# Finer-grained weight splits around the FFN loop and its tail, and a new order for the last head mixes on the Vector engine

A Trainium2 kernel in raw Bass, reviewed for correctness before it was run.

## The reference

~~~python
import math
import jax, jax.numpy as jnp
from jax import lax
import numpy as np
D_MODEL = 1024
BATCH = 1
SEQ = 256
DEPTH = 2
CHUNK = 64
N_PREV_CHUNKS = 8
BAND = CHUNK * (N_PREV_CHUNKS + 1)
MAX_REL = 128
HEAD_DIM = 64
MIX_WIDTH = D_MODEL
D_SB = MIX_WIDTH // 2
D_CA = MIX_WIDTH - D_SB
H_SB = D_SB // HEAD_DIM
H_CA = D_CA // HEAD_DIM
SB_QBLOCK = 128
D_FF = int(round(8 * D_MODEL / 3 / 256)) * 256
FFN_RESIDUAL = 0.5
ALPHA = (2 * DEPTH) ** 0.25
BETA_INIT = (8 * DEPTH) ** -0.25
LN_EPS = 1e-5
RMS_EPS = 1e-6
kernel_name = "hybrid_stickbreak_chunkattn_macaron_deepnorm"
def layer_norm(x, g, b):
    xf = x.astype(jnp.float32)
    mu = jnp.mean(xf, axis=-1, keepdims=True)
    xc = xf - mu
    var = jnp.mean(xc * xc, axis=-1, keepdims=True)
    y = xc * lax.rsqrt(var + LN_EPS) * g.astype(jnp.float32) + b.astype(jnp.float32)
    return y.astype(x.dtype)
def swiglu(x, w_gate, w_up, w_down):
    return (jax.nn.silu(x @ w_gate) * (x @ w_up)) @ w_down
def head_rmsnorm(o, g):
    of = o.astype(jnp.float32)
    of = of * lax.rsqrt(jnp.mean(of * of, axis=-1, keepdims=True) + RMS_EPS)
    b, s, h, d = o.shape
    return (of.reshape(b, s, h * d) * g.astype(jnp.float32)).astype(o.dtype)
def stick_breaking_attention(q, k, v):
    seq = q.shape[2]
    scale = 1.0 / math.sqrt(q.shape[-1])
    outs = []
    for i in range(seq // SB_QBLOCK):
        q0 = i * SB_QBLOCK
        q1 = q0 + SB_QBLOCK
        qi = q[:, :, q0:q1]
        kp = k[:, :, :q1]
        vp = v[:, :, :q1]
        z = jnp.einsum('bhqd,bhkd->bhqk', qi, kp).astype(jnp.float32) * scale
        t_pos = q0 + jnp.arange(SB_QBLOCK)[:, None]
        s_pos = jnp.arange(q1)[None, :]
        causal = s_pos < t_pos
        log_keep = jnp.where(causal, jax.nn.log_sigmoid(-z), 0.0)
        log_surv = lax.cumsum(log_keep, axis=3, reverse=True) - log_keep
        w = jnp.where(causal, jnp.exp(jax.nn.log_sigmoid(z) + log_surv), 0.0)
        outs.append(jnp.einsum('bhqk,bhkd->bhqd', w.astype(v.dtype), vp))
    return jnp.concatenate(outs, axis=2)
def chunked_rel_attention(q, k, v, rel_bias):
    b, seq, h, d = q.shape
    n_chunks = seq // CHUNK
    pad = N_PREV_CHUNKS * CHUNK
    scale = 1.0 / math.sqrt(d)
    k_pad = jnp.pad(k, ((0, 0), (pad, 0), (0, 0), (0, 0)))
    v_pad = jnp.pad(v, ((0, 0), (pad, 0), (0, 0), (0, 0)))
    qi = jnp.arange(CHUNK)[:, None]
    kj = jnp.arange(BAND)[None, :]
    rel = qi + pad - kj
    bias = rel_bias[:, jnp.clip(rel, -MAX_REL, MAX_REL) + MAX_REL].astype(jnp.float32)
    neg = jnp.finfo(jnp.float32).min
    def one_chunk(c):
        start = c * CHUNK
        qc = lax.dynamic_slice_in_dim(q, start, CHUNK, axis=1)
        kc = lax.dynamic_slice_in_dim(k_pad, start, BAND, axis=1)
        vc = lax.dynamic_slice_in_dim(v_pad, start, BAND, axis=1)
        sc = jnp.einsum('bqhd,bkhd->bhqk', qc, kc).astype(jnp.float32) * scale + bias
        valid = (start - pad + jnp.arange(BAND)) >= 0
        sc = jnp.where(valid[None, None, None, :], sc, neg)
        p = jax.nn.softmax(sc, axis=-1).astype(v.dtype)
        return jnp.einsum('bhqk,bkhd->bqhd', p, vc)
    out = lax.map(one_chunk, jnp.arange(n_chunks))
    return jnp.moveaxis(out, 0, 1).reshape(b, seq, h, d)
def setup_inputs(seed: int = 0) -> dict:
    key = jax.random.key(seed)
    ks = jax.random.split(key, 32)
    f32 = jnp.float32
    L, D, F = DEPTH, D_MODEL, D_FF
    std_d = D ** -0.5
    std_f = F ** -0.5
    def nrm(k, shape, std):
        return jax.random.normal(k, shape, f32) * std
    def gain(k, shape):
        return 1.0 + 0.02 * jax.random.normal(k, shape, f32)
    x = jax.random.normal(ks[0], (BATCH, SEQ, D), f32)
    w_in = jnp.concatenate([
        nrm(ks[1], (L, D, D_SB), std_d),
        nrm(ks[2], (L, D, D_SB), std_d),
        nrm(ks[3], (L, D, D_SB), std_d * BETA_INIT),
        nrm(ks[4], (L, D, D_CA), std_d),
        nrm(ks[5], (L, D, D_CA), std_d),
        nrm(ks[6], (L, D, D_CA), std_d * BETA_INIT),
    ], axis=-1)
    return {
        "x": x,
        "ffn1_w_gate": nrm(ks[7], (L, D, F), std_d),
        "ffn1_w_up": nrm(ks[8], (L, D, F), std_d),
        "ffn1_w_down": nrm(ks[9], (L, F, D), std_f * BETA_INIT),
        "ln1_g": gain(ks[10], (L, D)),
        "ln1_b": 0.02 * jax.random.normal(ks[11], (L, D), f32),
        "w_in": w_in,
        "rel_bias": 0.1 * jax.random.normal(ks[12], (L, H_CA, 2 * MAX_REL + 1), f32),
        "sb_out_g": gain(ks[13], (L, D_SB)),
        "ca_out_g": gain(ks[14], (L, D_CA)),
        "w_out": nrm(ks[15], (L, MIX_WIDTH, D), MIX_WIDTH ** -0.5 * BETA_INIT),
        "ln2_g": gain(ks[16], (L, D)),
        "ln2_b": 0.02 * jax.random.normal(ks[17], (L, D), f32),
        "ffn2_w_gate": nrm(ks[18], (L, D, F), std_d),
        "ffn2_w_up": nrm(ks[19], (L, D, F), std_d),
        "ffn2_w_down": nrm(ks[20], (L, F, D), std_f * BETA_INIT),
        "ln3_g": gain(ks[21], (L, D)),
        "ln3_b": 0.02 * jax.random.normal(ks[22], (L, D), f32),
    }
def reference(x, ffn1_w_gate, ffn1_w_up, ffn1_w_down, ln1_g, ln1_b, w_in, rel_bias,
              sb_out_g, ca_out_g, w_out, ln2_g, ln2_b, ffn2_w_gate, ffn2_w_up,
              ffn2_w_down, ln3_g, ln3_b):
    b, seq, _ = x.shape
    cuts = [D_SB, 2 * D_SB, 3 * D_SB, 3 * D_SB + D_CA, 3 * D_SB + 2 * D_CA]
    for l in range(DEPTH):
        x = layer_norm(ALPHA * x + FFN_RESIDUAL * swiglu(x, ffn1_w_gate[l], ffn1_w_up[l], ffn1_w_down[l]),
                       ln1_g[l], ln1_b[l])
        h = x @ w_in[l]
        qa, ka, va, qb, kb, vb = jnp.split(h, cuts, axis=-1)
        to_bhsd = lambda t, nh: t.reshape(b, seq, nh, HEAD_DIM).transpose(0, 2, 1, 3)
        oa = stick_breaking_attention(to_bhsd(qa, H_SB), to_bhsd(ka, H_SB), to_bhsd(va, H_SB))
        oa = oa.transpose(0, 2, 1, 3)
        to_bshd = lambda t, nh: t.reshape(b, seq, nh, HEAD_DIM)
        ob = chunked_rel_attention(to_bshd(qb, H_CA), to_bshd(kb, H_CA), to_bshd(vb, H_CA), rel_bias[l])
        mixed = jnp.concatenate([head_rmsnorm(oa, sb_out_g[l]), head_rmsnorm(ob, ca_out_g[l])], axis=-1)
        x = layer_norm(ALPHA * x + mixed @ w_out[l], ln2_g[l], ln2_b[l])
        x = layer_norm(ALPHA * x + FFN_RESIDUAL * swiglu(x, ffn2_w_gate[l], ffn2_w_up[l], ffn2_w_down[l]),
                       ln3_g[l], ln3_b[l])
    return x
_drawn_inputs = setup_inputs
def setup_inputs(seed=0):
    import zlib
    import numpy as np
    out = dict(_drawn_inputs(seed))
    spreads = {}
    factors = {}
    for name, (base, spread) in spreads.items():
        noise = np.random.default_rng([zlib.crc32(name.encode()), seed]).standard_normal(out[name].shape)
        drawn = base * np.exp(spread * noise) if base else spread * noise
        out[name] = __import__('jax').numpy.asarray(drawn.astype(out[name].dtype))
    for name, factor in factors.items():
        out[name] = (out[name] * factor).astype(out[name].dtype)
    return out
~~~

## The kernel before

This version passed the check below.

Parts that the change does not touch are left out, as marked.

~~~python
from contextlib import ExitStack
import numpy as np
import concourse.bass as bass
from concourse import mybir
ALU = mybir.AluOpType
ACT = mybir.ActivationFunctionType
F32 = mybir.dt.float32
F32R = mybir.dt.float32r
AX_X = mybir.AxisListType.X
P = 128
D = 1024
T = 256
DEPTH = 2
F = 2816
HD = 64
HEADS = 8
MAX_REL = 128
BAND = 2 * MAX_REL + P
KC = D // P
FP = F // (2 * P)
UW = 2048
LN_EPS = 1e-5
RMS_EPS = 1e-6
ALPHA = float((2 * DEPTH) ** 0.25)
QSCALE = 1.0 / 8.0
NEG = -3.0e38
FFN_UNITS = 3 * FP
WIN_UNITS = 12
WOUT_UNITS = 4
UNITS = 2 * FFN_UNITS + WIN_UNITS + WOUT_UNITS
SLOT_AT = (UW, 2 * UW, 0, 3 * UW)
# ... lines 32 to 35 left out
SF = FP - 2
STRASSEN = {1: (5, 6), 2: (2, 1), 3: (6, 3), 4: (0, 2), 5: (1, 0), 6: (4, 5), 7: (3, 4)}
ATT0 = FFN_UNITS
FFN_BASE = (0, FFN_UNITS + WIN_UNITS + WOUT_UNITS)
# ... lines 40 to 48 left out
LN_MEAN, LN_STEPS = 3, 8
SLOT, FILLED, PER_LAYER = unit_slots()
W_OUT_AT = (0, 3, 2, 1)
W_IN_AT = (3, 0, 2, 1, 0, 3, 2, 1, 0, 3, 2, 1)
W_IN = [(kind, part, half) for kind, part in (("q", 0), ("k", 0), ("q", 1), ("k", 1), ("v", 0), ("v", 1))
        for half in range(2)]
EVEN, ODD = (0, 2, 4, 6), (1, 3, 5, 7)
SB_BANKS = [(1, EVEN), (1, ODD), (0, EVEN[:2]), (0, ODD[:2]), (0, EVEN[2:]), (0, ODD[2:])]
SB_LATER = {2: 0, 3: 1, 4: 0, 5: 1}
SP_AT = (0, 1, 2, 3, 2, 3)
CA_BANKS = [(0, EVEN), (0, ODD), (1, EVEN[:2]), (1, ODD[:2]), (1, EVEN[2:]), (1, ODD[2:])]
# ... lines 60 to 67 left out
def trunk(nc, x_in, first_in, stream, ln_gb, mix_g, rel_band, out):
    ctx = ExitStack()
    with ctx:
        def sb(name, shape, dt=F32):
            return ctx.enter_context(nc.sbuf_tensor(name, shape, dt))
        def flat(tile):
            return tile[:, :, :].rearrange("p a b -> p (a b)")
        def sem(name):
            return ctx.enter_context(nc.semaphore(name))
# ... lines 77 to 90 left out
        SP_HI = [flat(h_hi)[:, 0:512], flat(hl_hi), sp_hi[:, 0, :], sp_hi[:, 1, :]]
        SP_LO = [flat(h_lo)[:, 0:512], flat(hl_lo), sp_lo[:, 0, :], sp_lo[:, 1, :]]
# ... lines 93 to 116 left out
        bank = [ctx.enter_context(nc.psum_tensor(f"bank{i}", [P, 512], F32)) for i in range(8)]
        Y = [[bank[4], bank[5]], [bank[6], bank[7]]]
        M = {k: bank[k] for k in range(1, 8)}
        FFN_Y = [[M[7], M[5]], [M[2], M[6]]]
        Z = [bank[2], bank[3], bank[4], bank[5], bank[2], bank[3]]
        S = [bank[6], bank[7]]
        refine = [sg, spare]
        SS = [bank[2], bank[3]]
        O = [[bank[4], bank[5]], [bank[0], bank[1]]]
        raw_ready = [sem(f"raw_ready{s}") for s in range(3)]
        half_ready = sem("half_ready")
        hi_ready = sem("hi_ready")
        lo_ready = sem("lo_ready")
        unit_used = sem("unit_used")
        x_loaded = sem("x_loaded")
        chunk_ready = [sem(f"chunk_ready{q}") for q in range(6)]
        x_chunk_hi = sem("x_chunk_hi")
        x_chunk_lo = sem("x_chunk_lo")
        g1_half_ready = sem("g1_half_ready")
        first_hi = sem("first_hi")
        first_lo = sem("first_lo")
        consts = sem("consts")
        pool_steps = sem("pool_steps")
        xn_done = sem("xn_done")
        xt_done = sem("xt_done")
        xhi_done = sem("xhi_done")
# ... lines 143 to 224 left out
        HALVES = [slice(0, UW // 2), slice(UW // 2, UW)]
        CHUNKS = ((0, 1), (1, 2), (2, 3), (3, 4), (4, 6), (6, 8))
# ... lines 227 to 235 left out
        FIRST_HI = 2 * (len(CHUNKS) - 1)
        FIRST_LO = 2 * len(CHUNKS)
# ... lines 238 to 341 left out
        def _(act):
# ... lines 343 to 399 left out
            def ffn(l, f):
# ... lines 401 to 418 left out
                if r < 0:
                    for half, c in enumerate(HALVES):
                        act.wait_ge((g1_half_ready, raw_ready[2])[half], 16)
                        nc.scalar.activation(w_hi[:, at(2, c)], raw[:, 2, c],
                                             ACT.Copy).then_inc((first_hi, hi_ready)[half], 1)
                    silu(0, 0)
                    for half, c in enumerate(HALVES):
                        act.wait_ge((half_ready, raw_ready[0])[half], 16)
                        nc.scalar.activation(w_hi[:, at(0, c)], raw[:, 0, c],
                                             ACT.Copy).then_inc((first_hi, hi_ready)[half], 1)
                    high_h(0)
                    first_unit_hi()
                    split_differences_hi(l, f, 0)
                    silu(1, 2)
                else:
# ... lines 434 to 439 left out
                    nc.scalar.activation(h_pair, bank[6][:, :].rearrange("p (c b t) -> p c b t", c=2, b=2),
                                         ACT.Copy).then_inc(hf_done, 1)
                    split_differences_hi(l, f, 0)
                    act.wait_ge(row_h_done, 2 * (2 * l + f))
# ... lines 444 to 447 left out
                if r < 0:
                    act.wait_ge(consts, 10)
                    nc.scalar.activation(neg_r[:, :, :], table[:, 1:4, :], ACT.Copy).then_inc(neg_ready, 1)
                def step(j):
                    act.wait_ge(unit_used, used(l, base + 3 * j + 1))
                    split_last_parts_hi(l, f, j)
                    act.wait_ge(hf_done, it(l, f, j) + 1)
                    silu(j + 1, 3 * j + 2)
                def copy_up(j, c):
                    act.wait_ge(*((unit_used, used(l, base + 3 * j)) if c else
                                  (up_first, (2 * l + f) * (SF - 1) + j - 1)))
                    nc.scalar.activation(ez[:, c, :], bank[0][:, :], ACT.Copy).then_inc(up_copied, 1)
                def next_gate(j):
                    split_hi(l, base + 3 * j + 5, 2, first[2] + 1 + j)
                def next_unit(j, gate=True):
                    if gate:
                        next_gate(j)
                    act.wait_ge(raw_ready[1], loaded(l, 1, first[1] + 2 + j))
                    act.wait_ge(pure_used, (2 * l + f) * (SF - 1) + j + 1)
                    split_pure_hi()
# ... lines 468 to 473 left out
                    split_hi(l, base + 3 * j + 6, 0, first[0] + 2 + j)
                    act.wait_ge(unit_used, used(l, base + 3 * j + 4))
                    high_h(j + 1)
                act.sem_inc(up_copied, 2)
# ... lines 478 to 482 left out
                next_gate(SF - 1)
                copy_up(SF, 0)
                copy_up(SF, 1)
                split_hi(l, base + 3 * SF + 3, 0, first[0] + 1 + SF)
                act.wait_ge(unit_used, used(l, base + 3 * SF + 1))
                act.wait_ge(hf_done, it(l, f, SF) + 1)
                nc.scalar.activation(h_hi[:, 0:4, :].rearrange("p (c b) t -> p c b t", c=2), h_pair,
                                     ACT.Copy).then_inc(hhi_done, 1)
                split_hi(l, base + 3 * SF + 4, 1, first[1] + 1 + SF)
                silu(FP - 1, 3 * SF + 2)
                split_hi(l, base + 3 * SF + 5, 2, first[2] + 1 + SF)
                if r < 3 * DEPTH - 2:
                    split_hi(l, base + FFN_UNITS, 0, first[0] + FP, into=3, after=base + 3 * SF + 1)
                act.wait_ge(hf_done, it(l, f, FP - 1) + 1)
                nc.scalar.activation(hl_hi[:, :, :].rearrange("p c (b t) -> p c b t", b=2), h_pair,
                                     ACT.Copy).then_inc(hhi_done, 1)
                if r < 3 * DEPTH - 2:
                    split_second_hi(l, first[1] + FP, base + 3 * SF + 3, 0)
                nc.scalar.preload_act_table_set("natural_log_exp_and_others")
            def evacuate(l, a):
                kind, part, half = W_IN[a]
                two = bank[a % 2][:, :].rearrange("p (c t) -> p c t", c=2)
                act.wait_ge(unit_used, used(l, ATT0 + a))
                if kind == "q":
                    nc.scalar.activation(qT[:, 4 * part + 2 * half:4 * part + 2 * half + 2, :], two,
                                         ACT.Copy, scale=QSCALE).then_inc(unit_evac, 1)
                else:
                    nc.scalar.activation(kT[:, 4 * part + 2 * half:4 * part + 2 * half + 2, :], two,
                                         ACT.Copy).then_inc(unit_evac, 1)
            def evacuate_v(l, part, tb):
                act.wait_ge(*((unit_used, used(l, ATT0 + 9 + 2 * part)) if tb else (v_block, 2 * l + part + 1)))
                if part == 1 and tb == 1:
                    nc.scalar.activation(v[:, 1, 512:768], bank[1][:, 0:256], ACT.Copy).then_inc(v_last, 1)
                    nc.scalar.activation(v[:, 1, 768:1024], bank[1][:, 256:512], ACT.Copy).then_inc(unit_evac, 1)
                else:
                    nc.scalar.activation(v[:, tb, 512 * part:512 * part + 512], bank[tb][:, :],
                                         ACT.Copy).then_inc(unit_evac, 1)
            def log_keep(l, b):
                e = ez[:, b % 2, :]
# ... lines 522 to 529 left out
            def softplus_hi(l, b):
# ... lines 531 to 533 left out
                nc.scalar.activation(by_head(SP_HI[SP_AT[b]], SB_BANKS[b][1]), sb_view(stick_t, b),
                                     ACT.Copy).then_inc(sp_hi_done, 1)
            def weights(l, b):
                act.wait_ge(c_done, l * 6 + (b + 1))
# ... lines 538 to 554 left out
            def square_hi(l, part, i):
                act.wait_ge(sq_done, l * 4 + (2 * part + i + 1))
                nc.scalar.activation(SP_HI[i], ez[:, i, :], ACT.Copy).then_inc(sq_hi_done, 1)
            def head_rstd(l, part, i):
                g = l * 4 + (2 * part + i)
# ... lines 560 to 565 left out
            def turned(l, b):
                act.wait_ge(x_done, l * 6 + (b + 1))
                nc.scalar.activation(ca_view(soft_t, b), by_head(S[b % 2], CA_BANKS[b][1]),
                                     ACT.Copy).then_inc(pt_done, 1)
            def mixed_hi(l, part, i):
                act.wait_ge(unit_used, used(l, ATT0 + WIN_UNITS - 1))
                act.wait_ge(mix_done, l * 4 + (2 * part + i + 1))
                c = slice(4 * part + 2 * i, 4 * part + 2 * i + 2)
                nc.scalar.activation(xT_hi[:, c, :], qT[:, c, :], ACT.Copy).then_inc(mhi_done, 1)
            def attention(l):
# ... lines 576 to 584 left out
                for tb in range(2):
                    act.wait_ge(q_turned, 2 * l + tb + 1)
                    nc.scalar.activation(qT[:, 0:4, tb * P:(tb + 1) * P],
                                         bank[6 + tb][:, :].rearrange("p (c t) -> p c t", c=4),
                                         ACT.Copy).then_inc(unit_evac, 1)
                w_in_hi(l, 5)
                for a in range(2, 4):
# ... lines 592 to 645 left out
            for q in range(len(CHUNKS)):
                act.wait_ge(chunk_ready[q], 16)
                nc.scalar.activation(xT_hi[:, CHUNKS[q][0]:CHUNKS[q][1], :], x_chunk(q),
                                     ACT.Copy).then_inc(x_chunk_hi, 1)
                for s in range(2):
                    nc.scalar.activation(w_hi[:, at(s, w_chunk(q))], chunk_part(q, 1 + s),
                                         ACT.Copy).then_inc(hi_ready if q == len(CHUNKS) - 1 else first_hi, 1)
            for l in range(DEPTH):
                ffn(l, 0)
                after_ln(l, 0)
                attention(l)
                after_ln(l, 1)
                ffn(l, 1)
                after_ln(l, 2)
        @block.vector
        def _(dve):
            def split_lo(l, rel, slot):
                dve.wait_ge(hi_ready, l * UNITS + (rel + 1))
                nc.vector.tensor_tensor(w_lo[:, at(slot)], raw[:, slot, :], w_hi[:, at(slot)].bitcast(F32),
                                        ALU.subtract).then_inc(lo_ready, 1)
            def split_lo_into(l, rel, slot, into):
                dve.wait_ge(hi_ready, l * UNITS + (rel + 1))
                nc.vector.tensor_tensor(w_lo[:, at(into)], raw[:, slot, :], w_hi[:, at(into)].bitcast(F32),
                                        ALU.subtract).then_inc(lo_ready, 1)
            def weight_differences(l, f, j, filled):
                dve.wait_ge(raw_ready[1], loaded(l, 1, filled))
                dve.wait_ge(lo_ready, split(l, FFN_BASE[f] + 3 * j + 1))
                r = raw[:, 1, :].rearrange("p (c d) -> p c d", c=2)
                nc.vector.tensor_tensor(wsum[:, 0:1024], r[:, 1, :], r[:, 0, :], ALU.subtract).then_inc(wsum_done, 1)
            def weight_additions():
                r = raw[:, 1, :].rearrange("p (c d) -> p c d", c=2)
                nc.vector.tensor_tensor(wsum[:, 1024:2048].rearrange("p (c d) -> p c d", c=2),
                                        r[:, :, 0:512], r[:, :, 512:1024], ALU.add).then_inc(wsum_done, 1)
# ... lines 679 to 683 left out
            def split_pure_lo(l, f, j):
                c = at(1, seven(0, 2))
                dve.wait_ge(hi_part, 2 * strassen(l, f, j) + 1)
                nc.vector.tensor_tensor(w_lo[:, c], raw[:, 1, 512:1536], w_hi[:, c].bitcast(F32),
                                        ALU.subtract).then_inc(lo_part, 1)
            def split_differences_lo(l, f, j):
                c = at(1, seven(2, 2))
                dve.wait_ge(hi_part, 2 * strassen(l, f, j) + 2)
                nc.vector.tensor_tensor(w_lo[:, c], wsum[:, 0:1024], w_hi[:, c].bitcast(F32),
                                        ALU.subtract).then_inc(lo_part, 1)
            def split_last_parts_lo(l, rel):
                c = at(1, seven(4, 3))
                dve.wait_ge(hi_ready, l * UNITS + (rel + 1))
                nc.vector.tensor_tensor(w_lo[:, c], wsum[:, 1024:2560], w_hi[:, c].bitcast(F32),
                                        ALU.subtract).then_inc(lo_ready, 1)
            def split_half_lo(half, slot=0, into=0):
                c = HALVES[half]
                nc.vector.tensor_tensor(w_lo[:, at(into, c)], raw[:, slot, c], w_hi[:, at(into, c)].bitcast(F32),
                                        ALU.subtract).then_inc((first_lo, lo_ready)[half], 1)
            def split_second_lo(l, p, rel, into, halves=(0, 1)):
                for half in halves:
                    dve.wait_ge(*((hi_ready, l * UNITS + (rel + 1)) if half else
                                  (first_hi, phase(l, p) + FIRST_HI + 2)))
                    split_half_lo(half, 1, into)
            def w_out_lo(l, i):
                split_lo_into(l, ATT0 + WIN_UNITS + i, SLOT[ATT0 + WIN_UNITS + i], W_OUT_AT[i])
            def x_lo(count, groups):
                for g in groups:
                    tb, half = divmod(g, 2)
                    dve.wait_ge(xhi_done, (count - 1) * 4 + (g + 1))
                    part = slice(4 * half, 4 * half + 4), slice(tb * P, (tb + 1) * P)
                    nc.vector.tensor_tensor(xT_lo[:, part[0], part[1]],
                                            bank[g][:, :].rearrange("p (c t) -> p c t", c=4),
                                            xT_hi[:, part[0], part[1]].bitcast(F32),
                                            ALU.subtract).then_inc(xlo_done, 1)
            def layer_norm(l, p):
                dve.wait_ge(xn_done, phase(l, p) * 4 + 4)
# ... lines 721 to 728 left out
                for tb in range(2):
                    n = phase(l, p) * 2 + tb
                    k = [0]
                    def done(ins):
                        k[0] += 1
                        ins.then_inc(ln_step, 1)
                    def after(count):
                        dve.wait_ge(ln_step, n * LN_STEPS + count)
                    for half, cols in enumerate(halves):
# ... lines 738 to 766 left out
                    dve.wait_ge(rstd_done, n + 1)
                    y = lt[:, tb, 1:2]
                    done(nc.vector.tensor_scalar(lt[:, tb, 3:4], y, y, lt[:, tb, 2:3], ALU.mult, ALU.mult))
                    after(k[0])
                    done(nc.vector.tensor_scalar(lt[:, tb, 4:5], lt[:, tb, 3:4], 1.5, y, ALU.add, ALU.mult))
                    assert k[0] == LN_STEPS
                    after(k[0])
                    for half in range(2):
                        if half == 1 and more:
                            x_lo(phase(l, p + 1), (1,))
                        if tb == 1 or not final:
                            normalised(tb, half)
                    if p != 1 and not final and tb == 0:
                        split_second_lo(l, p + 1, FFN_BASE[p // 2] + FFN_UNITS + 1, 0, (1,))
                if not final:
                    x_lo(phase(l, p + 1), (2, 3))
            def gather(l, f, half_of):
                n = 2 * l + f
                def add(count, tb, half, m, op, first=False, after=0):
                    cols = slice(512 * half, 512 * half + 512)
                    dve.wait_ge(m_done, n * 5 + count)
                    if after:
                        dve.wait_ge(m_read, n * 8 + after)
                    nc.vector.scalar_tensor_tensor(out=xn[:, tb, cols], in0=xn[:, tb, cols],
                                                   scalar=ALPHA if first else 1.0, in1=M[m][:, :],
                                                   op0=ALU.mult, op1=op).then_inc(m_read, 1)
# ... lines 793 to 804 left out
            def ffn(l, f):
                base = FFN_BASE[f]
                def gated(j, rel, source, first=False):
                    if not first:
                        dve.wait_ge(hlo_done, it(l, f, j))
                    dve.wait_ge(silu_done, it(l, f, j) + 1)
                    dve.wait_ge(unit_used, used(l, base + rel))
                    four = "p (c b t) -> p c b t"
                    nc.vector.scalar_tensor_tensor(out=h_pair, in0=sg.rearrange(four, c=2, b=2), scalar=0.5,
# ... lines 814 to 835 left out
                def low_h(j):
                    dve.wait_ge(hhi_done, it(l, f, j) + 1)
                    nc.vector.tensor_tensor(h_lo[:, :, :], hs[:, 1:8, :], h_hi[:, :, :].bitcast(F32),
                                            ALU.subtract).then_inc(hlo_done, 1)
                def gated_rows(r, tb):
                    dve.wait_ge(*((silu_done, it(l, f, 0) + 1) if tb else (row_silu, r + 1)))
# ... lines 842 to 846 left out
                if r < 0:
                    for half in range(2):
                        dve.wait_ge(*((hi_ready, 3) if half else (first_hi, FIRST_HI + 1)))
                        split_half_lo(half, 2, 2)
                    gated(0, 1, bank[7], first=True)
                    h_sums(0)
                    for half in range(2):
                        dve.wait_ge(*((hi_ready, 4) if half else (first_hi, FIRST_HI + 2)))
                        split_half_lo(half)
                    weight_sums(l, f, 0, FILLED[base + 1] + 1)
# ... lines 857 to 870 left out
                for j in range(1):
                    split_last_parts_lo(l, base + 3 * j + 4)
                    if j == 0 and r < 0:
                        gated(j + 1, 3 * j + 3, bank[6])
                        split_lo(l, base + 3 * j + 5, 2)
                        weight_sums(l, f, j + 1, FILLED[base + 1] + 2 + j)
                    elif j == 0:
                        split_lo(l, base + 3 * j + 5, 2)
                        gated(j + 1, 3 * j + 3, bank[7])
                        weight_sums(l, f, j + 1, FILLED[base + 1] + 2 + j)
                    h_sums(j + 1)
                    split_pure_lo(l, f, j + 1)
                    if r < 0:
                        low_h(j + 1)
                        split_lo(l, base + 3 * j + 6, 0)
                        split_differences_lo(l, f, j + 1)
                    else:
                        split_differences_lo(l, f, j + 1)
                        low_h(j + 1)
                        split_lo(l, base + 3 * j + 6, 0)
                with dve.Fori(1, SF - 1) as j:
                    split_last_parts_lo(l, base + 3 * j + 4)
                    weight_sums(l, f, j + 1, FILLED[base + 1] + 2 + j)
                    split_pure_lo(l, f, j + 1)
                    split_lo(l, base + 3 * j + 5, 2)
                    up_sum(j + 1, 0)
                    split_differences_lo(l, f, j + 1)
                    up_sum(j + 1, 1)
                    h_sums(j + 1)
                    split_lo(l, base + 3 * j + 6, 0)
                    low_h(j + 1)
                split_last_parts_lo(l, base + 3 * SF + 1)
                split_lo(l, base + 3 * SF + 2, 2)
                gather(l, f, 0)
                up_sum(SF, 0)
                gather(l, f, 1)
                up_sum(SF, 1)
                gather(l, f, 2)
                split_lo(l, base + 3 * SF + 3, 0)
                dve.wait_ge(hhi_done, it(l, f, SF) + 1)
                nc.vector.tensor_tensor(h_lo[:, 0:4, :].rearrange("p (c b) t -> p c b t", c=2), h_pair,
                                        h_hi[:, 0:4, :].bitcast(F32).rearrange("p (c b) t -> p c b t", c=2),
                                        ALU.subtract).then_inc(hlo_done, 1)
                split_lo(l, base + 3 * SF + 4, 1)
                split_lo(l, base + 3 * SF + 5, 2)
                last = 2 * l + f == 2 * DEPTH - 1
                gated(FP - 1, 3 * SF + 3, bank[4])
                if not last:
                    dve.wait_ge(hi_ready, l * UNITS + (base + FFN_UNITS + 1))
                    c = at(3, HALVES[0])
                    nc.vector.tensor_tensor(w_lo[:, c], raw[:, 0, HALVES[0]], w_hi[:, c].bitcast(F32), ALU.subtract)
                dve.wait_ge(hhi_done, it(l, f, FP - 1) + 1)
                nc.vector.tensor_tensor(hl_lo[:, :, :].rearrange("p c (b t) -> p c b t", b=2), h_pair,
                                        hl_hi[:, :, :].bitcast(F32).rearrange("p c (b t) -> p c b t", b=2),
                                        ALU.subtract).then_inc(hlo_done, 1)
                if not last:
                    c = at(3, HALVES[1])
                    nc.vector.tensor_tensor(w_lo[:, c], raw[:, 0, HALVES[1]], w_hi[:, c].bitcast(F32),
                                            ALU.subtract).then_inc(lo_ready, 1)
                    split_second_lo(l, 2 * f + 1, base + FFN_UNITS + 1, 0, (0,))
            def w_in_lo(l, a):
                split_lo_into(l, ATT0 + a, SLOT[ATT0 + a], W_IN_AT[a])
            def softplus(l, b):
                dve.wait_ge(lz_done, l * 6 + (b + 1))
                nc.vector.scalar_tensor_tensor(out=sb_view(stick_t, b), in0=by_head(Z[b], SB_BANKS[b][1]),
                                               scalar=0.0, in1=by_head(ez[:, b % 2, :], SB_BANKS[b][1]),
                                               op0=ALU.max, op1=ALU.add).then_inc(sp_done, 1)
            def softplus_lo(l, b):
                heads = SB_BANKS[b][1]
                dve.wait_ge(sp_hi_done, l * 6 + (b + 1))
                nc.vector.tensor_tensor(by_head(SP_LO[SP_AT[b]], heads), sb_view(stick_t, b),
                                        by_head(SP_HI[SP_AT[b]], heads).bitcast(F32),
                                        ALU.subtract).then_inc(sp_lo_done, 1)
            def score_sum(l, b):
                qb, heads = CA_BANKS[b]
# ... lines 946 to 970 left out
            def square_lo(l, part, i):
                dve.wait_ge(sq_hi_done, l * 4 + (2 * part + i + 1))
                nc.vector.tensor_tensor(SP_LO[i], ez[:, i, :], SP_HI[i].bitcast(F32),
                                        ALU.subtract).then_inc(sq_lo_done, 1)
            def mix_rstd(l, part, i):
                g = l * 4 + (2 * part + i)
                y2, y = refine[i], ez[:, i, :]
# ... lines 978 to 983 left out
                nc.vector.scalar_tensor_tensor(out=y, in0=y2, scalar=-3.0, in1=y,
                                               op0=ALU.add, op1=ALU.mult).then_inc(newton, 1)
            def mix_heads(l, part, i):
                g = l * 4 + (2 * part + i)
                dve.wait_ge(newton, 2 * g + 2)
# ... lines 989 to 994 left out
            def mixed_lo(l, part, i):
                dve.wait_ge(mhi_done, l * 4 + (2 * part + i + 1))
                c = slice(4 * part + 2 * i, 4 * part + 2 * i + 2)
                nc.vector.tensor_tensor(xT_lo[:, c, :], qT[:, c, :], xT_hi[:, c, :].bitcast(F32),
                                        ALU.subtract).then_inc(mlo_done, 1)
            def attention(l):
                for a in range(2, 7):
# ... lines 1002 to 1036 left out
                w_out_lo(l, 1)
                turned(l, 3)
                mix_rstd(l, 0, 0)
                mix_heads(l, 0, 0)
                mix_rstd(l, 0, 1)
                mixed_lo(l, 0, 0)
                mix_heads(l, 0, 1)
                w_out_lo(l, 2)
                square_lo(l, 1, 0)
                square_lo(l, 1, 1)
                mixed_lo(l, 0, 1)
                w_out_lo(l, 3)
                for i in range(2):
                    mix_rstd(l, 1, i)
                    mix_heads(l, 1, i)
                mixed_lo(l, 1, 0)
                mixed_lo(l, 1, 1)
                split_lo_into(l, FFN_BASE[1], 0, 0)
                split_second_lo(l, 2, FFN_BASE[1] + 1, 3)
            for q in range(len(CHUNKS)):
                k = slice(CHUNKS[q][0], CHUNKS[q][1])
                dve.wait_ge(x_chunk_hi, q + 1)
                nc.vector.tensor_tensor(xT_lo[:, k, :], x_chunk(q), xT_hi[:, k, :].bitcast(F32),
                                        ALU.subtract).then_inc(x_chunk_lo, 1)
                for s in range(2):
                    c = at(s, w_chunk(q))
                    last = q == len(CHUNKS) - 1
                    dve.wait_ge(*((hi_ready, s + 1) if last else (first_hi, 2 * q + s + 1)))
                    nc.vector.tensor_tensor(w_lo[:, c], chunk_part(q, 1 + s), w_hi[:, c].bitcast(F32),
                                            ALU.subtract).then_inc(first_lo, 1)
            for l in range(DEPTH):
                ffn(l, 0)
# ... lines 1069 to 1074 left out
        def _(pe):
            def three(o, w, x, start, stop, again=False):
                nc.tensor.matmul(o, w[0], x[0], start=start, stop=False, skip_group_check=again)
                nc.tensor.matmul(o, w[0], x[1], start=False, stop=False, skip_group_check=again)
                return nc.tensor.matmul(o, w[1], x[0], start=False, stop=stop, skip_group_check=again)
            def columns(l, rel, slot, out_bank, halves=(0, 1)):
                pe.wait_ge(lo_ready, split(l, rel))
                for c in halves:
                    for kc in range(KC):
# ... lines 1084 to 1086 left out
                if halves[-1] == 1:
                    last.then_inc(unit_used, 1)
                return last
            def value_rows(l, part, tb, half):
                a = 8 + 2 * part
                if half == 0:
                    pe.wait_ge(unit_evac, l * WIN_UNITS + (a + tb - 1))
                    pe.wait_ge(lo_ready, split(l, ATT0 + a + 1))
                t = slice(tb * P, (tb + 1) * P)
                c0 = UW if part == 0 else 0
# ... lines 1097 to 1102 left out
                if half == 1:
                    last.then_inc(*((unit_used, 2) if tb else (v_block, 1)))
            def down(slot, hi, lo, c0, tbs, start=False, stop=False, halves=(0, 1), turn=None):
                for tb in tbs:
                    for half in halves:
# ... lines 1108 to 1132 left out
            def row_products(l, rel, tb, count, turn=None):
# ... lines 1134 to 1136 left out
                def product(x, part, kc, start=False, stop=False):
                    return plain(o, x[:, kc, t], w[part][:, :, kc * 256:(kc + 1) * 256], start, stop)
                pe.wait_ge(hi_ready, l * UNITS + (rel + 2))
                for half in range(2):
                    pe.wait_ge(xhi_done, (count - 1) * 4 + (2 * tb + half + 1))
                    for kc in range(4 * half, 4 * half + 4):
                        product(xT_hi, 0, kc, start=kc == 0)
                pe.wait_ge(lo_ready, split(l, rel + 1))
                for kc in range(KC):
                    product(xT_hi, 1, kc)
# ... lines 1147 to 1155 left out
                else:
                    last.then_inc(unit_used, 2)
            def first_pair(l, rel, count, units):
                turn_x(0, count, 1)
# ... lines 1160 to 1162 left out
            def first_three(l):
                def products(slot, into, kcs, w, x):
                    for c in range(2):
                        for kc in kcs:
# ... lines 1167 to 1170 left out
                    return last
                def all_three(slot, into, kcs, x_lo_at, w_lo_at):
                    products(slot, into, kcs, w_hi, xT_hi)
                    if x_lo_at:
# ... lines 1175 to 1178 left out
                for q, (k0, k1) in enumerate(CHUNKS):
                    pe.wait_ge(x_chunk_hi, q + 1)
                    final = q == len(CHUNKS) - 1
                    for s, into in ((0, bank[0]), (1, bank[7])):
                        pe.wait_ge(*((hi_ready, s + 1) if final else (first_hi, 2 * q + s + 1)))
                        last = all_three(s, into, range(k0, k1), 0 if s else q + 1,
                                         (first_lo, 2 * q + s + 1))
                        if final:
                            last.then_inc(unit_used, 1)
                pe.wait_ge(silu_done, it(l, 0, 0) + 1)
                for half in range(2):
                    pe.wait_ge(*((hi_ready, 3) if half else (first_hi, FIRST_HI + 1)))
                    last = all_three(2, bank[0], range(4 * half, 4 * half + 4), 0,
                                     (lo_ready, split(0, 2)) if half else (first_lo, FIRST_LO + 1))
                last.then_inc(unit_used, 1)
            def fill(count):
                for i in range(count):
# ... lines 1196 to 1198 left out
            def last_used(n, units):
                pe.wait_ge(y_done, n * 4 + 4)
                pe.sem_inc(unit_used, units)
            def ffn(l, f, count):
                base = FFN_BASE[f]
                def gate(j):
                    pe.wait_ge(silu_done, it(l, f, j) + 1)
                    pe.wait_ge(up_copied, 2 * wide(l, f, j) + 2)
                    columns(l, base + 3 * j + 2, 2, bank[0])
                def up_half(j, c):
                    if c == 0:
                        pe.wait_ge(silu_done, it(l, f, j) + 2)
                        pe.wait_ge(lo_ready, split(l, base + 3 * j + 3))
                    else:
                        pe.wait_ge(up_copied, 2 * wide(l, f, j + 1) + 1)
                    for kc in range(KC):
                        w = at(0, slice(kc * 256 + c * P, kc * 256 + (c + 1) * P))
                        if kc % 2 == 0:
                            plain(bank[0][:, :], w_hi[:, w], xT[:, :, kc, :], start=kc == 0)
                            last = plain(bank[0][:, 0:T], w_lo[:, w], xT_hi[:, kc, :])
                        else:
                            plain(bank[0][:, 0:T], w_lo[:, w], xT_hi[:, kc, :])
                            last = plain(bank[0][:, :], w_hi[:, w], xT[:, :, kc, :], stop=kc == KC - 1)
                    last.then_inc(unit_used if c else up_first, 1)
                def product(m, start, signal=None):
                    a, b = STRASSEN[m]
# ... lines 1225 to 1229 left out
                def step(j, start=False, stop=False):
# ... lines 1231 to 1241 left out
                    up_half(j, 1)
                    pe.wait_ge(lo_ready, split(l, base + 3 * j + 4))
                    product(1, start, finished)
                    product(6, start)
# ... lines 1246 to 1264 left out
                for i, m in enumerate(order):
# ... lines 1266 to 1269 left out
                    elif i == 4:
                        pe.wait_ge(lo_ready, split(l, base + 4))
                    elif i == 6:
                        pe.wait_ge(hf_done, it(l, f, 1) + 1)
# ... lines 1274 to 1279 left out
                columns(l, base + 3 * SF + 3, 0, bank[4])
                pe.wait_ge(hlo_done, it(l, f, FP - 1))
                pe.wait_ge(lo_ready, split(l, base + FFN_UNITS - 2))
                pe.wait_ge(m_read, (2 * l + f) * 8 + 8)
                hl = [t[:, :, :].rearrange("p c (b t) -> p (c b) t", b=2) for t in (hl_hi, hl_lo)]
                for tb in range(2):
                    for half in range(2):
                        last = pair(1, (h_hi, h_lo), tb, half)
                    if tb == 1:
                        last.then_inc(unit_used, 1)
                    if tb == 0:
                        pe.wait_ge(hlo_done, it(l, f, FP))
# ... lines 1292 to 1451 left out
_ARGS = ["x", "ffn1_w_gate", "ffn1_w_up", "ffn1_w_down", "ln1_g", "ln1_b", "w_in", "rel_bias", "sb_out_g",
# ... lines 1453 to 1473 left out
def kernel(**inputs):
# ... lines 1475 to 1498 left out
    args = [nc.dram_tensor(k, a.shape, F32, kind="ExternalInput").ap() for k, a in arrays.items()]
    out = nc.dram_tensor("out", (T, D), F32, kind="ExternalOutput").ap()
# ... lines 1501 to 1504 left out
~~~

## The change

The change aims to let the Tensor engine start sooner by publishing split weights in smaller pieces. Inside the FFN loop the low part of each up-projection unit is made in two column halves, so the first 128 output columns can be multiplied while the second half is still being split. At the FFN tail the first unit of the next phase is split in two load halves, and the low parts of the next two units are finished before the layer norm instead of partly inside it. In attention, one low split of the mixed heads moves ahead of the last head scaling, as part 0 already does.

~~~diff
--- before.py
+++ after.py
@@ -125,9 +125,11 @@
         O = [[bank[4], bank[5]], [bank[0], bank[1]]]
         raw_ready = [sem(f"raw_ready{s}") for s in range(3)]
         half_ready = sem("half_ready")
         hi_ready = sem("hi_ready")
+        next_first_hi = sem("next_first_hi")
         lo_ready = sem("lo_ready")
+        up_lo_first = sem("up_lo_first")
         unit_used = sem("unit_used")
         x_loaded = sem("x_loaded")
         chunk_ready = [sem(f"chunk_ready{q}") for q in range(6)]
         x_chunk_hi = sem("x_chunk_hi")
@@ -491,9 +493,13 @@
                 split_hi(l, base + 3 * SF + 4, 1, first[1] + 1 + SF)
                 silu(FP - 1, 3 * SF + 2)
                 split_hi(l, base + 3 * SF + 5, 2, first[2] + 1 + SF)
                 if r < 3 * DEPTH - 2:
-                    split_hi(l, base + FFN_UNITS, 0, first[0] + FP, into=3, after=base + 3 * SF + 1)
+                    act.wait_ge(half_ready, loaded(l, 0, first[0] + FP))
+                    act.wait_ge(unit_used, used(l, base + 3 * SF + 1))
+                    for c, ready, done in zip(HALVES, (half_ready, raw_ready[0]), (next_first_hi, hi_ready)):
+                        act.wait_ge(ready, loaded(l, 0, first[0] + FP))
+                        nc.scalar.activation(w_hi[:, at(3, c)], raw[:, 0, c], ACT.Copy).then_inc(done, 1)
                 act.wait_ge(hf_done, it(l, f, FP - 1) + 1)
                 nc.scalar.activation(hl_hi[:, :, :].rearrange("p c (b t) -> p c b t", b=2), h_pair,
                                      ACT.Copy).then_inc(hhi_done, 1)
                 if r < 3 * DEPTH - 2:
@@ -662,8 +668,15 @@
             def split_lo(l, rel, slot):
                 dve.wait_ge(hi_ready, l * UNITS + (rel + 1))
                 nc.vector.tensor_tensor(w_lo[:, at(slot)], raw[:, slot, :], w_hi[:, at(slot)].bitcast(F32),
                                         ALU.subtract).then_inc(lo_ready, 1)
+            def split_up_lo(l, rel, c):
+                cols = slice(c * P, (c + 1) * P)
+                dve.wait_ge(hi_ready, l * UNITS + (rel + 1))
+                raw_c, hi_c, lo_c = (t.rearrange("p (k d) -> p k d", k=KC)[:, :, cols]
+                                     for t in (raw[:, 0, :], w_hi[:, at(0)], w_lo[:, at(0)]))
+                nc.vector.tensor_tensor(lo_c, raw_c, hi_c.bitcast(F32),
+                                        ALU.subtract).then_inc((up_lo_first, lo_ready)[c], 1)
             def split_lo_into(l, rel, slot, into):
                 dve.wait_ge(hi_ready, l * UNITS + (rel + 1))
                 nc.vector.tensor_tensor(w_lo[:, at(into)], raw[:, slot, :], w_hi[:, at(into)].bitcast(F32),
                                         ALU.subtract).then_inc(lo_ready, 1)
@@ -699,10 +712,10 @@
             def split_half_lo(half, slot=0, into=0):
                 c = HALVES[half]
                 nc.vector.tensor_tensor(w_lo[:, at(into, c)], raw[:, slot, c], w_hi[:, at(into, c)].bitcast(F32),
                                         ALU.subtract).then_inc((first_lo, lo_ready)[half], 1)
-            def split_second_lo(l, p, rel, into, halves=(0, 1)):
-                for half in halves:
+            def split_second_lo(l, p, rel, into):
+                for half in range(2):
                     dve.wait_ge(*((hi_ready, l * UNITS + (rel + 1)) if half else
                                   (first_hi, phase(l, p) + FIRST_HI + 2)))
                     split_half_lo(half, 1, into)
             def w_out_lo(l, i):
@@ -775,10 +788,8 @@
                         if half == 1 and more:
                             x_lo(phase(l, p + 1), (1,))
                         if tb == 1 or not final:
                             normalised(tb, half)
-                    if p != 1 and not final and tb == 0:
-                        split_second_lo(l, p + 1, FFN_BASE[p // 2] + FFN_UNITS + 1, 0, (1,))
                 if not final:
                     x_lo(phase(l, p + 1), (2, 3))
             def gather(l, f, half_of):
                 n = 2 * l + f
@@ -881,14 +892,16 @@
                     h_sums(j + 1)
                     split_pure_lo(l, f, j + 1)
                     if r < 0:
                         low_h(j + 1)
-                        split_lo(l, base + 3 * j + 6, 0)
+                        split_up_lo(l, base + 3 * j + 6, 0)
+                        split_up_lo(l, base + 3 * j + 6, 1)
                         split_differences_lo(l, f, j + 1)
                     else:
                         split_differences_lo(l, f, j + 1)
                         low_h(j + 1)
-                        split_lo(l, base + 3 * j + 6, 0)
+                        split_up_lo(l, base + 3 * j + 6, 0)
+                        split_up_lo(l, base + 3 * j + 6, 1)
                 with dve.Fori(1, SF - 1) as j:
                     split_last_parts_lo(l, base + 3 * j + 4)
                     weight_sums(l, f, j + 1, FILLED[base + 1] + 2 + j)
                     split_pure_lo(l, f, j + 1)
@@ -896,10 +909,11 @@
                     up_sum(j + 1, 0)
                     split_differences_lo(l, f, j + 1)
                     up_sum(j + 1, 1)
                     h_sums(j + 1)
-                    split_lo(l, base + 3 * j + 6, 0)
+                    split_up_lo(l, base + 3 * j + 6, 0)
                     low_h(j + 1)
+                    split_up_lo(l, base + 3 * j + 6, 1)
                 split_last_parts_lo(l, base + 3 * SF + 1)
                 split_lo(l, base + 3 * SF + 2, 2)
                 gather(l, f, 0)
                 up_sum(SF, 0)
@@ -913,22 +927,24 @@
                                         ALU.subtract).then_inc(hlo_done, 1)
                 split_lo(l, base + 3 * SF + 4, 1)
                 split_lo(l, base + 3 * SF + 5, 2)
                 last = 2 * l + f == 2 * DEPTH - 1
+                if not last:
+                    dve.wait_ge(next_first_hi, 2 * l + f + 1)
+                    c = at(3, HALVES[0])
+                    nc.vector.tensor_tensor(w_lo[:, c], raw[:, 0, HALVES[0]], w_hi[:, c].bitcast(F32), ALU.subtract)
                 gated(FP - 1, 3 * SF + 3, bank[4])
                 if not last:
                     dve.wait_ge(hi_ready, l * UNITS + (base + FFN_UNITS + 1))
-                    c = at(3, HALVES[0])
-                    nc.vector.tensor_tensor(w_lo[:, c], raw[:, 0, HALVES[0]], w_hi[:, c].bitcast(F32), ALU.subtract)
+                    c = at(3, HALVES[1])
+                    nc.vector.tensor_tensor(w_lo[:, c], raw[:, 0, HALVES[1]], w_hi[:, c].bitcast(F32),
+                                            ALU.subtract).then_inc(lo_ready, 1)
                 dve.wait_ge(hhi_done, it(l, f, FP - 1) + 1)
                 nc.vector.tensor_tensor(hl_lo[:, :, :].rearrange("p c (b t) -> p c b t", b=2), h_pair,
                                         hl_hi[:, :, :].bitcast(F32).rearrange("p c (b t) -> p c b t", b=2),
                                         ALU.subtract).then_inc(hlo_done, 1)
                 if not last:
-                    c = at(3, HALVES[1])
-                    nc.vector.tensor_tensor(w_lo[:, c], raw[:, 0, HALVES[1]], w_hi[:, c].bitcast(F32),
-                                            ALU.subtract).then_inc(lo_ready, 1)
-                    split_second_lo(l, 2 * f + 1, base + FFN_UNITS + 1, 0, (0,))
+                    split_second_lo(l, 2 * f + 1, base + FFN_UNITS + 1, 0)
             def w_in_lo(l, a):
                 split_lo_into(l, ATT0 + a, SLOT[ATT0 + a], W_IN_AT[a])
             def softplus(l, b):
                 dve.wait_ge(lz_done, l * 6 + (b + 1))
@@ -1045,12 +1061,13 @@
                 square_lo(l, 1, 0)
                 square_lo(l, 1, 1)
                 mixed_lo(l, 0, 1)
                 w_out_lo(l, 3)
-                for i in range(2):
-                    mix_rstd(l, 1, i)
-                    mix_heads(l, 1, i)
+                mix_rstd(l, 1, 0)
+                mix_heads(l, 1, 0)
+                mix_rstd(l, 1, 1)
                 mixed_lo(l, 1, 0)
+                mix_heads(l, 1, 1)
                 mixed_lo(l, 1, 1)
                 split_lo_into(l, FFN_BASE[1], 0, 0)
                 split_second_lo(l, 2, FFN_BASE[1] + 1, 3)
             for q in range(len(CHUNKS)):
@@ -1207,10 +1224,11 @@
                     columns(l, base + 3 * j + 2, 2, bank[0])
                 def up_half(j, c):
                     if c == 0:
                         pe.wait_ge(silu_done, it(l, f, j) + 2)
+                        pe.wait_ge(up_lo_first, (2 * l + f) * (SF - 1) + j)
+                    else:
                         pe.wait_ge(lo_ready, split(l, base + 3 * j + 3))
-                    else:
                         pe.wait_ge(up_copied, 2 * wide(l, f, j + 1) + 1)
                     for kc in range(KC):
                         w = at(0, slice(kc * 256 + c * P, kc * 256 + (c + 1) * P))
                         if kc % 2 == 0:
~~~

## The check

The check is the build for the chip, then a run in the instruction-level simulator with its race detector on. The run must end, and the outputs must be finite and agree with the reference within bounds. The ways it can end:

A. it passes
B. a data race: two accesses to the same memory (SBUF, PSUM or DRAM) that nothing orders, a PSUM bank conflict among them
C. a semaphore race: a wait that different increments can meet, or an increment or clear that is not ordered with a wait and can change what the wait sees
D. deadlock or hang: instructions wait on each other for ever, whether the build finds the cycle, the simulator stops, or the run times out
E. NaN or inf turns up in an output or on the way
F. wrong values: finite, but they differ from the reference by more than the check allows
G. a read of memory that was never written or still holds another tile's data, or an access out of bounds
H. the build refuses the kernel: no space, an operand or instruction that the hardware rules do not allow, or a check of the builder such as low-precision accumulation
I. the chip stops the program with an error

## The review, before the run

**1. `up_lo_first`, producer to consumer.** The Vector engine increments it in `split_up_lo(..., 0)`: once in `for j in range(1)`, then in `Fori(1, SF - 1)`. With SF = 9 that is 1 + 7 = 8 per FFN.
- The trip at j splits unit `base + 3j + 6`. `up_half(j, 0)` consumes unit `base + 3j + 3`, made at trip j − 1, so the count needed is 8(2l+f) + j. The wait says exactly that.
- `copy_up` counts `up_first` from `(2 * l + f) * (SF - 1) + j - 1`, and `act.sem_inc(up_copied, 2)` stands in for up 1. `up_half` therefore runs for j = 1..8 and never for 0.

**2. Memory of the split unit.** `[p, 8, 256]` sliced by `cols` matches the Tensor engine's `kc * 256 + c * P`.
- Half 0 waits for `hi_ready`, so `up_lo_first` also covers `w_hi`. Half 1 is covered by `lo_ready`, now waited for in the `else` branch.
- The engine can read half-0 columns while half 1 is being written. The bytes are disjoint but interleaved. `xT_hi` is already written in strided token halves while the other half is multiplied.
- In the `Fori` trips the write after the previous unit's reads is safe: `hi_ready` for slot 0 follows `copy_up(..., 1)`, which waits for that unit's `unit_used`.
- A reload of `raw` slot 0 that waits on `lo_ready` stays safe, because only half 1 increments it, after both reads.

**3. Half 1 after `low_h(j + 1)`.** `low_h(j)` needs `high_h(j)`, which needs `unit_used` of unit 3j + 1, from Tensor step j − 1. On the Tensor engine the delayed half is first needed by step j's `up_half(j, 1)`. There is no cycle. The order of `lo_ready` stays 3j+4, 3j+5, 3j+6.

**4. FFN tail, `next_first_hi`.** There is one increment per FFN except the last, and the wait is `2l + f + 1`. The guards `r < 3 * DEPTH - 2` and `not last` must select the same calls; they do if r is −1, 1, 2, 4.
- The Vector engine now blocks before `gated(FP - 1)`. ScalarE reaches the increment before its own `hf_done` wait for FP − 1.
- The increment needs `unit_used` of 3·SF + 1, already implied by `silu(FP - 1, 3 * SF + 2)`. It also needs the slot-0 load, whose previous contents were released by `split_lo(3·SF + 3)`, earlier in Vector order.
- Slot 3 overlaps Strassen parts 4 to 6. The `unit_used` wait passes through ScalarE to the Vector engine and covers both `w_hi` and `w_lo`.

**5. `half_ready`, the place that deserves the least trust.** The loading code is not shown. The visible use waits for 16 on the first half of the first slot-0 load. The new wait needs `loaded(l, 0, first[0] + FP)`, so every slot-0 load, attention included, must increment it. If it were a one-time semaphore like `g1_half_ready`, ScalarE would stop in the first FFN. Its place beside `raw_ready` and the use of the same `loaded` count favour a per-load semaphore. The first of the two `half_ready` waits is redundant and harmless.

**6. `split_second_lo` moved whole into the FFN.** ScalarE's `split_second_hi` is called before the layer norm with no argument choosing halves, so `hi_ready` for the second half should not depend on Vector layer-norm work. Its unit, `base + FFN_UNITS + 1`, still follows `base + FFN_UNITS` in `lo_ready`. Slot 0 is free after up 10, which `split_second_hi` is given as `base + 3 * SF + 3`. `first_hi` targets are unchanged. The shown callers use the new signature.

**7. Attention order.** `mixed_lo(l, 1, 0)` needs `mhi_done` 4l + 3, which needs `mix_done` 4l + 3 from `mix_heads(l, 1, 0)`, already issued. The chunks of `qT` and `xT_lo` are disjoint from those of `mix_heads(l, 1, 1)`. The `mlo_done` order is unchanged.

**Safe in passing.** Each new semaphore has one incrementing engine. Every `w_lo` column is written before use. `bitcast` on a strided slice already occurs in `x_lo`. The arithmetic is unchanged.

Chances: A 82%, B 4%, C 3%, D 8%, E 0.5%, F 1%, G 0.5%, H 1%, I 0%.

Forecast: A.

## The result

The version passed the check. It also gave the right result on a Trainium2 chip.

## An earlier try

An earlier version of this change deadlocked:

~~~text
DeadlockException: Deadlock detected!
simulate(): machine quiescent with 39 timeline(s) still parked — deadlock:
  core 0 I-1103: parked on SemWait { wait: SyncWait { sync_type: semaphore, id: 143, ant_name: Some("up_first"), wait_mode: sem_ge_reg, wait_value: None, wait_reg: Some("Activation_tmp_1100") }, receive_overhead_ns: 8 }
  core 0 I-2387: parked on SemWait { wait: SyncWait { sync_type: semaphore, id: 144, ant_name: Some("up_copied"), wait_mode: sem_ge_reg, wait_value: None, wait_reg: Some("DVE_tmp_2384") }, receive_overhead_ns: 7 }
  core 0 I-2389: parked on DeviceAcquire { device: Engine { engine: DVE, component: WAIT_STAGE }, role: OTHER, parts: DeviceParts { mask: 65535, mode: 0 } }
  core 0 I-4972: parked on DeviceAcquire { device: Engine { engine: PE, component: WAIT_STAGE }, role: OTHER, parts: DeviceParts { mask: 65535, mode: 0 } }
  core 0 I-4972: parked on SemWait { wait: SyncWait { sync_type: semaphore, id: 107, ant_name: Some("up_lo_first"), wait_mode: sem_ge_reg, wait_value: None, wait_reg: Some("PE_tmp_4955") }, receive_overhead_ns: 29 }
[cut]
~~~

From that version to this one:

~~~diff
--- before.py
+++ after.py
@@ -1219,19 +1219,19 @@
             def ffn(l, f, count):
                 base = FFN_BASE[f]
                 def gate(j):
                     pe.wait_ge(silu_done, it(l, f, j) + 1)
                     pe.wait_ge(up_copied, 2 * wide(l, f, j) + 2)
                     columns(l, base + 3 * j + 2, 2, bank[0])
                 def up_half(j, c):
                     if c == 0:
                         pe.wait_ge(silu_done, it(l, f, j) + 2)
-                        pe.wait_ge(up_lo_first, wide(l, f, j) + 1)
+                        pe.wait_ge(up_lo_first, (2 * l + f) * (SF - 1) + j)
                     else:
                         pe.wait_ge(lo_ready, split(l, base + 3 * j + 3))
                         pe.wait_ge(up_copied, 2 * wide(l, f, j + 1) + 1)
                     for kc in range(KC):
                         w = at(0, slice(kc * 256 + c * P, kc * 256 + (c + 1) * P))
                         if kc % 2 == 0:
                             plain(bank[0][:, :], w_hi[:, w], xT[:, :, kc, :], start=kc == 0)
                             last = plain(bank[0][:, 0:T], w_lo[:, w], xT_hi[:, kc, :])
                         else:
~~~

## Which parts matter

Each of these was run through the same check:

- the change without its part at lines 917 to 921 (from `gated(FP - 1, 3 * SF + 3, bank[4])`) of the kernel before: deadlocked ("DeadlockException: Deadlock detected! / simulate(): machine quiescent with 54 timeline(s) still parked — deadlock: /   core 0 I-2067: parked on SemWait { wait: SyncWait { sync_type: semaphore, id: 125, ant_name: Some("xhi_done"), wait_mode: sem_ge_imm, wait_value: Some(3), wait_reg: None }, receive_overhead_ns: 7 }")

## Why

**The count on `up_lo_first` holds, and one slip there is known to hang.** The Vector engine increments it in `split_up_lo(..., 0)`: once in `for j in range(1)` and seven times in `Fori(1, SF - 1)`, with SF = 9. That is 8 per FFN. Write n for 2l+f. Trip j makes unit 3j + 6 and `up_half(j, 0)` uses unit 3j + 3, made at trip j − 1. When `up_half(j, 0)` is due, 8n + j increments can exist, and the wait asks for `(2 * l + f) * (SF - 1) + j`.

The earlier try asked for `wide(l, f, j) + 1`. The body of `wide` is left out, but its uses fix it. `up_copied` rises 18 per FFN: 2 from `act.sem_inc(up_copied, 2)` and 2 from the pair of `copy_up` calls for each j = 2..9, the calls that match `up_half` for j = 1..8. The wait `2 * wide(l, f, j + 1) + 1` in `up_half(j, 1)` must fit `copy_up(j + 1, 0)`, which brings the count to 18n + 2j + 1. So `wide(l, f, j)` is 9n + j − 1, and the earlier wait was 9n + j. It is right for n = 0 and n too high after that.

For n = 1 it needs the split of trip j itself. In Vector order within that trip, `up_sum(j + 1, 0)` stands before `split_up_lo(l, base + 3 * j + 6, 0)`. `copy_up(j + 1, 0)` waits for `up_first` at 8n + j, which `up_half(j, 0)` increments when done. So the Tensor engine waits for `up_lo_first`, the Vector engine for `up_copied`, and ScalarE for `up_first`. Those are the three semaphores in the printed dump. The FFN in which it stopped is not printed; n ≥ 1 follows from the count.

**The interleaved column halves.** Half 0 is covered by `up_lo_first`, half 1 by `pe.wait_ge(lo_ready, split(l, base + 3 * j + 3))` in the `else` branch. Their columns are disjoint. Only half 1 increments `lo_ready`, so that semaphore still rises once per unit, in the old order 3j + 4, 3j + 5, 3j + 6.

**Half 1 behind `low_h(j + 1)`.** That call needs `high_h(j + 1)`, which waits for unit 3j + 4 from Tensor step j. Step j uses unit 3j + 3, whose second half came a trip earlier. No cycle closes.

**The FFN tail.** The increment of `lo_ready` for unit `base + FFN_UNITS` moved from behind the `hl_lo` subtraction to in front of it. The run without lines 917 to 921 puts the old text back there. That text subtracts half 0 with no increment, while the rest of the change has already removed the old half 1. `lo_ready` is then one short, and half 1 of that `w_lo` is never made.

The printed wait, `xhi_done` at 3, fits group 2 of `x_lo(phase(l, p + 1), (2, 3))` after the first FFN. In Vector order that stands before the next `lo_ready` increments in `attention`. The Tensor engine's `row_products` waits for `lo_ready, split(l, rel + 1)`. That the second block is turned only after this wait would close the cycle, but those lines are left out and the engine of the printed wait is not named.

**`next_first_hi` and `half_ready`.** There is one `next_first_hi` increment per FFN but the last, against `2 * l + f + 1`, and ScalarE issues it before its `hf_done` wait for FP − 1. The pass shows that `half_ready` reaches `loaded(l, 0, first[0] + FP)`; the loads that raise it are left out.

**Not settled.** The attention order and the whole move of `split_second_lo` were not taken out alone (not run). No run shows whether any of this is faster.

## On a chip

This version also gave the right result on a Trainium2 chip, but no number of runs or timings is shown. One point rests on engine order: half 0 of the slot-3 `w_lo` has no increment of its own, and the `lo_ready` increment on half 1 speaks for both. The Trainium skill's page "PSUM — Partial Sum Buffer" calls the VectorE queue strict FIFO and says that updates attached to an engine instruction fire on its completion.

## The review in hindsight

The forecast was right. The deciding step was the first: "1 + 7 = 8 per FFN", with unit 3j + 3 made at trip j − 1, so "the count needed is 8(2l+f) + j". The earlier try failed on exactly this number, with a stride of 9 in place of 8.

Step 3 also held: on the Tensor engine the delayed half is first needed by the next step's `up_half(j + 1, 1)`, so `low_h(j + 1)` in front of it closes no cycle. Step 4 checked the producer and consumer of `next_first_hi` and found the wait reachable, as the pass confirms.

Two things were left unsaid. The review named `half_ready` as the place of least trust, because its loads are not printed. Among the places it could check, the new counter `up_lo_first` was a fragile one: it rises by `SF - 1` per FFN beside `up_copied`, which rises by 2·SF, a stride of SF in `wide`, and a wait written on the neighbour's scale is right in the first FFN only. The review counted it correctly without saying how close the wrong count lies. It also did not say that the `lo_ready` increment at the tail moved across two places which must change together; the run with one part left out hung on that.

## What to carry to other kernels

When a new semaphore is added beside older ones in a loop that runs several times, count its increments over one whole pass and use that number as the stride of the wait. A neighbour's counter with a different stride can agree in the first pass and hang in the second. When an increment moves to another place, check that each unit it counts still gets exactly one: a run that kept the removal without the new increment deadlocked.
